# A change to a kernel

A Trainium2 kernel in raw Bass. Each change is traced through the code before it is run; then its result is given, and at the end why.

## The inputs

From the reference program:

~~~python
D_MODEL = 1024
BATCH = 1
SEQ = 512
DEPTH = 2
M_HEADS = 4
M_HEAD_DIM = 256
M_WIDTH = M_HEADS * M_HEAD_DIM
M_CHUNK = 128
CONV_WIDTH = 5
ATT_SLOTS = 8
ATT_HEAD_DIM = 64
ATT_PATTERNS = ((128, 1), (512, 4), (2048, 16))
N_PATTERNS = 3
ATT_HEADS = ATT_SLOTS * N_PATTERNS
ATT_WIDTH = ATT_HEADS * ATT_HEAD_DIM
ATT_OUT = ATT_SLOTS * ATT_HEAD_DIM
D_FF = -(-8 * D_MODEL // (3 * 256)) * 256
DN_ALPHA = (2 * DEPTH) ** 0.25
DN_BETA = (8 * DEPTH) ** -0.25
LN_EPS = 1e-5
NEG = -1e30
IN_SECTIONS = (2 * M_WIDTH, M_WIDTH, M_WIDTH, 4 * M_HEADS, 3 * ATT_WIDTH, 2 * D_MODEL)
N_IN = sum(IN_SECTIONS)
HEAD_DIM = 64
EPS = 1e-6
LRU_WIDTH = D_MODEL // 2
LRU_BLOCKS = 8
LRU_BLOCK = LRU_WIDTH // LRU_BLOCKS
LRU_CONV = 4
LRU_C = 8.0
SB_HEADS = 8
SB_WIDTH = SB_HEADS * HEAD_DIM
Q_BLOCK = 128
N_EVEN_SPLITS = 5
SWA_HEADS = D_MODEL // HEAD_DIM
SWA_KV_HEADS = 4
SWA_GROUP = SWA_HEADS // SWA_KV_HEADS
WINDOW = 128
D_FF_2 = 2816
FFN_CONV = 3
N_EVEN = (DEPTH + 1) // 2
def setup_inputs(seed=0):
    out = dict(first_inputs(seed))
    for name, value in second_inputs(seed + 1).items():
        if name != "x":
            out[name + "_2"] = value
    return out
def setup_inputs(seed=0):
    import zlib
    import numpy as np
    out = dict(_drawn_inputs(seed))
    spreads = {}
    factors = {'conv_w': 5.983,
     'conv_b': 64.0,
     'gn_w': 8.0,
     'b_ada': 5.513,
     'norm_mix_g_2': 8.0,
     'norm_ffn_g_2': 7.621,
     'ev_conv_b_2': 4.595,
     'ev_ba_2': 8.0,
     'ev_bx_2': 8.0,
     'ev_qn_g_2': 8.0,
     'ev_kn_g_2': 21.799,
     'od_qn_g_2': 24.319,
     'od_kn_g_2': 28.196,
     'od_sinks_2': 64.0,
     'ffn_conv_b_2': 8.0}
    for name, (base, spread) in spreads.items():
        noise = np.random.default_rng([zlib.crc32(name.encode()), seed]).standard_normal(out[name].shape)
        drawn = base * np.exp(spread * noise) if base else spread * noise
        out[name] = __import__('jax').numpy.asarray(drawn.astype(out[name].dtype))
    for name, factor in factors.items():
        out[name] = (out[name] * factor).astype(out[name].dtype)
    return out
~~~

## The kernel

This version passes the check below. Parts that the changes do not touch are left out, as marked.

~~~python
from contextlib import ExitStack
import numpy as np
import concourse.bass as bass
from concourse import mybir
from concourse.alu_op_type import AluOpType as ALU
F32 = mybir.dt.float32
F32R = mybir.dt.float32r
ACT = mybir.ActivationFunctionType
AX = mybir.AxisListType
S = 512
D = 1024
NT = D // 128
FF = 2816
FT = FF // 128
ALPHA = float(4 ** 0.25)
LN_EPS = 1e-5
# ... lines 17 to 20 left out
NRAW, NSPLIT, AHEAD = 5, 4, 3
CH = 1024
KB = 1024
BASE = 16512
# ... lines 25 to 60 left out
    at, plan = 0, {}
# ... lines 62 to 72 left out
    def rearrange(self, *_, **__):
        return self
# ... lines 75 to 85 left out
class Lane:
    def __init__(self, e, name, sems, count, at):
        self.e, self.name, self.sems, self.count, self.at, self.past = e, name, sems, count, at, {}
# ... lines 89 to 95 left out
    def wait_ge(self, sem, n):
        if n > self.past.get(sem, 0):
            self.past[sem] = n
            self.e.wait_ge(self.sems.get(sem), n)
    def prior(self):
        return self.name, self.count.get(self.name, 0)
    def af(self, o, i, f, *keys, **k):
        return self.e.activation(o, i, f, **k).then_inc(*self.done(*keys))
    def cp(self, o, i, *keys):
        if self.name == "act":
            return self.e.activation(o, i, ACT.Copy).then_inc(*self.done(*keys))
        return self.e.tensor_copy(o, i).then_inc(*self.done(*keys))
    def tt(self, o, a, b, op, *keys):
        return self.e.tensor_tensor(o, a, b, op).then_inc(*self.done(*keys))
    def ts(self, o, a, s1, s2, op0, op1, *keys):
        if s2 is None:
            return self.e.tensor_scalar(o, a, s1, None, op0).then_inc(*self.done(*keys))
        return self.e.tensor_scalar(o, a, s1, s2, op0, op1).then_inc(*self.done(*keys))
    def stt(self, o, a, s, b, op0, op1, *keys):
        return self.e.scalar_tensor_tensor(out=o, in0=a, scalar=s, in1=b, op0=op0, op1=op1).then_inc(*self.done(*keys))
    def recip(self, o, i, *keys):
        return self.e.reciprocal(o, i).then_inc(*self.done(*keys))
    def red(self, o, i, op, *keys, **k):
        return self.e.tensor_reduce(o, i, AX.X, op, **k).then_inc(*self.done(*keys))
# ... lines 120 to 126 left out
    def dma(self, o, i, sem, *keys):
        return self.e.dma_start(o, i).then_inc(*self.done(*keys, sem=sem, by=16))
    def mm(self, o, l, r, start, stop, *keys):
        m = self.e.matmul(o, l, r, start=start, stop=stop)
        return m.then_inc(*self.done(*keys)) if keys else m
# ... lines 132 to 134 left out
def program(nc, A, out, order):
# ... lines 136 to 138 left out
    lin_end = {} if dry else order["lin"]
# ... lines 140 to 142 left out
    def on(name, *key):
        return name, 0 if dry else known[name, key[0] if len(key) == 1 else key]
    def at(name, kb, shape, dt=F32, base=ARENA):
        if dry:
            return Null()
        n = names[name] = names.get(name, 0) + 1
        return nc.alloc_sbuf_tensor_at(f"{name}_{n}", list(shape), dt, offset=base + int(kb * KB))
# ... lines 150 to 153 left out
    his = [at(f"whi{i}", 20 + 4 * i, [128, CH], F32R, BASE) for i in range(NSPLIT)]
    los = [at(f"wlo{i}", 36 + 4 * i, [128, CH], F32R, BASE) for i in range(NSPLIT)]
    H = at("H", 52, [128, NT, S], F32, BASE)
    UH = at("UH", 68, [128, NT, S], F32R, BASE)
    UL = at("UL", 84, [128, NT, S], F32R, BASE)
# ... lines 159 to 164 left out
    AD = at("AD", cb, [128, 4, 48], F32, BASE)
    cb += 0.75
    SM = at("SM", cb, [128, 160], F32, BASE)
# ... lines 168 to 180 left out
    CS = SM[:, 0:16]
# ... lines 182 to 184 left out
    S1, B1, GB = (SM[:, 64 + 8 * i:72 + 8 * i] for i in range(3))
    EPS_LN, EPS_RMS, WARM = SM[:, 104:105], SM[:, 105:106], SM[:, 106:107]
    DN = SM[:, 120:128]
    def vec(name, i, j, n=1):
        a = plan[(name, i)][0] + j
        return VT[:, a:a + n]
    def ad(blk, j, t=0, n=8):
        return AD[:, blk, 8 * j + t:8 * j + t + n]
    PS = [Null()] * 8 if dry else [nc.psum_tensor(f"ps{i}", [128, 512], F32).__enter__() for i in range(8)]
    bank_out, turn = {}, {}
    LIN, LIN4, AUX, ADA = (0, 1), (0, 1, 2, 3), (4, 5, 6), (7,)
    def bank(p, group, key, *emptied_by):
        b = group[turn.get(group, 0) % len(group)]
        turn[group] = turn.get(group, 0) + 1
        for name, k in bank_out.get(b, ()):
            p.wait_ge(*on(name, k))
        bank_out[b] = emptied_by
        bank_of[key] = b
        return PS[b]
    def ps(key):
        return PS[bank_of.get(key, 0)]
    fed = {"pe": 0, "act": 0, "pool": 0, "fill": 0, "dfill": 0}
    def take(spec):
        i = fed["pe"]
        fed["pe"] += 1
        if dry:
            chunks.append(spec)
        assert chunks[i] == spec, (i, chunks[i], spec)
        return i
    rank = {}
    def split_slot(i):
        while len(rank) <= i:
            n = len(rank)
            rank[n] = 0 if n == 0 else rank[n - 1] + (1 if chunks[n - 1][0] else 0)
        return rank[i] % NSPLIT
    def landed(i):
        return f"w{i % NRAW}", 16 * (i // NRAW + 1)
    def sp_load(s, i):
        split, name, lay, k0, kn, c0, cw = chunks[i]
        if i >= NRAW:
            if chunks[i - NRAW][0]:
                s.wait_ge(*on("pool", "lo", i - NRAW))
            else:
                s.wait_ge(*on("dve", "acd", i - NRAW))
        src = A[name][lay][k0 * 128:(k0 + kn) * 128, c0:c0 + cw].rearrange("(t p) n -> p t n", p=128)
# ... lines 230 to 232 left out
    def act_split(a, upto):
        while fed["act"] < min(upto, len(chunks)):
            i = fed["act"]
            fed["act"] += 1
            if not chunks[i][0]:
                continue
            q, n = split_slot(i), chunks[i][4] * chunks[i][6]
            a.wait_ge(*landed(i))
            if q in free_after:
                a.wait_ge(*on("pe", "used", free_after[q]))
            free_after[q] = i
            a.cp(his[q][:, 0:n], raws[i % NRAW][:, 0:n], ("hi", i))
    def pool_split(g, upto):
        while fed["pool"] < min(upto, len(chunks)):
            i = fed["pool"]
            fed["pool"] += 1
            if not chunks[i][0]:
                continue
            q, n = split_slot(i), chunks[i][4] * chunks[i][6]
            g.wait_ge(*on("act", "hi", i))
            g.tt(los[q][:, 0:n], raws[i % NRAW][:, 0:n], his[q][:, 0:n].bitcast(F32), ALU.subtract, ("lo", i))
    def soon(*key):
        return lin_end[key] + 1 + AHEAD
    def pe_lin(p, jobs, KT, XH, XL, xw=None, group=LIN):
        banks = [bank(p, group, key, ev) for key, _, _, _, ev in jobs]
        for k0 in range(0, KT, 8):
            kn = min(8, KT - k0)
            cs = [take((True, name, lay, k0, kn, c0, 128)) for _, name, lay, c0, _ in jobs]
            for kt in range(kn):
                k = k0 + kt
                for job, i, o in zip(jobs, cs, banks):
                    q = split_slot(i)
                    wh, wl = (x[q][:, kt * 128:(kt + 1) * 128] for x in (his, los))
                    if kt == 0:
                        p.wait_ge(*on("act", "hi", i))
                    if xw:
                        p.wait_ge(*xw(k)[0])
                    p.mm(o[:, :], wh, XH[:, k, :], k == 0, False)
                    if kt == 0:
                        p.wait_ge(*on("pool", "lo", i))
                    p.mm(o[:, :], wl, XH[:, k, :], False, False)
                    if xw:
                        p.wait_ge(*xw(k)[1])
                    if kt < kn - 1:
                        p.mm(o[:, :], wh, XL[:, k, :], False, False)
                    else:
                        p.mm(o[:, :], wh, XL[:, k, :], False, k == KT - 1, ("used", i), job[0])
                        lin_end[job[0]] = i
    def pe_rows(p, key, name, lay, c0, blocks, group, emptied_by, XH, XL, xw, between=None):
        banks = [bank(p, group, key + (i,), emptied_by[i]) for i in range(len(blocks))]
        for k0 in range(0, NT, 2):
            i = take((True, name, lay, k0, 2, c0, 512))
            q = split_slot(i)
            p.wait_ge(*on("act", "hi", i))
            for kt in range(2):
                k = k0 + kt
                wh, wl = (x[q][:, kt * 512:(kt + 1) * 512] for x in (his, los))
                if xw:
                    p.wait_ge(*xw(k)[0])
                    p.wait_ge(*xw(k)[1])
                for b, ((cols, m), bk) in enumerate(zip(blocks, banks)):
                    o = bk[0:m, :]
                    p.mm(o, XH[:, k, cols], wh, k == 0, False)
                    if kt == 0 and b == 0:
                        p.wait_ge(*on("pool", "lo", i))
                    p.mm(o, XH[:, k, cols], wl, False, False)
                    end = kt == 1 and b == len(blocks) - 1
                    ks = ([("used", i)] if end else []) + ([key + (b,)] if k == NT - 1 else [])
                    p.mm(o, XL[:, k, cols], wh, False, k == NT - 1, *ks)
# ... lines 302 to 314 stand in the diff
            return
        p.wait_ge(*on("dve", "acc", u))
        o = bank(p, ADA, ("adr", u), ("dve", ("ad", u)))
# ... lines 318 to 333 stand in the diff
                w = raws[i % NRAW][:, kt * 512:(kt + 1) * 512]
                k = CS[:, 8 * (blk // 2) + 2 * n + kt:8 * (blk // 2) + 2 * n + kt + 1]
                ks = [("acd", i)] if kt else []
                if n + kt == 0:
                    v.ts(ACC[:, :], w, k, None, ALU.mult, None)
                else:
                    v.wait_ge(*v.prior())
                    v.stt(ACC[:, :], w, k, ACC[:, :], ALU.mult, ALU.add, *ks, *([("acc", u)] if n == 3 and kt else []))
            return
        v.wait_ge(*on("pe", "adr", u))
        if blk > 1:
            v.wait_ge(*on("dve", "vt", "all"))
        v.tt(AD[:, blk, 4 * q:4 * q + 4], ps(("adr", u))[:, 0:4],
             vec("b_ada" if blk < 2 else "ada_b_2", blk % 2, 4 * q, 4), ALU.add, ("ad", u))
    def wait_ada(v, blk, *js):
        for j in js:
            v.wait_ge(*on("dve", "ad", 12 * blk + 2 * j + 1))
# ... lines 351 to 356 stand in the diff
            for i in range(n):
                a, _ = plan[(name, i)]
                if nr == 1:
                    for x in range(2):
                        s.dma(rows[a % 128:a % 128 + 1, a // 128, 64 * x:64 * x + 64], A[name], sem, "all")
                    continue
                if name in ("c", "c_2", "ev_ba_2", "ev_bx_2", "ev_lam_2"):
                    src = A[name].rearrange("a (r p) -> (a r) p", p=128)
                elif name in ("conv_w", "ffn_conv_w_2", "ev_conv_w_2"):
                    src = A[name][i].rearrange("a (r p) -> (a r) p", p=128)
                else:
                    src = A[name][i].rearrange("(r p) -> r p", p=128)
                r = 0
                while r < nr:
                    t, q = divmod(a + r, 128)
                    m = min(nr - r, 128 - q)
                    s.dma(rows[q:q + m, t, :], src[r:r + m, :], sem, "all")
                    r += m
    def sp_program(s):
# ... lines 376 to 384 stand in the diff
                    s.dma(BG[:, j:j + 1], A["b_gates"][j].rearrange("(a b) -> a b", b=1), "misc", "all")
# ... lines 386 to 400 stand in the diff
                     *([("xt", kt)] if b == 3 else []))
    def dve_start(v):
        v.memset(EPS_LN, LN_EPS)
# ... lines 404 to 463 stand in the diff
            n = min(4, ngrp - t0)
            o = bank(p, AUX, ("vt", t0), ("dve", ("vt", t0)))
            for t in range(n):
                p.tr(o[:, t * 128:(t + 1) * 128], rows[:, t0 + t, :], ident, *([("vt", t0)] if t == n - 1 else []))
        o = bank(p, AUX, "skb", ("dve", "skb"))
        p.wait_ge(*on("misc", "all"))
        p.mm(o[:, 0:16], CO[0:1, C_ONE:C_ONE + 128], SK, True, True, "skb")
    def dve_vectors(v):
        for t0 in range(1, ngrp, 4):
            n = min(4, ngrp - t0)
            v.wait_ge(*on("pe", "vt", t0))
            v.cp(VT[:, t0 * 128:(t0 + n) * 128], ps(("vt", t0))[:, 0:n * 128], ("vt", t0), ("vt", "all"))
        v.wait_ge(*on("pe", "skb"))
        v.cp(SKB, ps("skb")[:, 0:16], "skb")
        lam = vec("ev_lam_2", 0, 0, 4)
        v.wait_ge(*on("dve", "vt", "all"))
        v.stt(C8, lam, -1.0, lam, ALU.mult, ALU.min, "c8a")
        v.ts(LM, lam, -1.0, 0.0, ALU.mult, ALU.max)
        for i, (vn, sc) in enumerate((("ev_qn_g_2", 0.125), ("ev_kn_g_2", 1.0),
                                      ("od_qn_g_2", 0.125), ("od_kn_g_2", 1.0))):
            v.ts(QG[:, i:i + 1], vec(vn, 0, 0, 1), sc, None, ALU.mult, None, "qg")
# ... lines 485 to 489 left out
    def dve_decay(v):
        v.wait_ge(*on("act", "c8b"))
        v.tt(C8, C8, LM, ALU.add)
        v.wait_ge(*v.prior())
        v.ts(C8, C8, 8.0, None, ALU.mult, None, "c8")
# ... lines 495 to 499 left out
    def lo_lane(nid, kt):
        return "pool" if nid != "n0" and kt in (1, 3, 5) else "dve"
    def xu(nid):
        return lambda k: (on("act", "uh", nid, k), on(lo_lane(nid, k), "ul", nid, k))
    def dve_lo(v, nid, kt, sq):
        if lo_lane(nid, kt) == "dve":
            v.wait_ge(*on("act", "uh", nid, kt))
            v.tt(UL[:, kt, :], sq[kt % 2][:, :], UH[:, kt, :].bitcast(F32), ALU.subtract, ("ul", nid, kt))
    def pool_lo(g, nid):
        sq = norm_tiles(nid)[0]
        for kt in (1, 3, 5):
            g.wait_ge(*on("act", "uh", nid, kt))
            g.tt(UL[:, kt, :], sq[kt % 2][:, :], UH[:, kt, :].bitcast(F32), ALU.subtract, ("ul", nid, kt))
    def pe_norm_ln(p, nid, mod):
        sq = norm_tiles(nid)[0]
        o = bank(p, AUX, ("var", nid), ("act", ("sd", nid)))
        for kt in range(NT):
            p.wait_ge(*on("act", "sqr", nid, kt))
            p.mm(o[:, :], ones, sq[kt % 2][:, :], kt == 0, kt == NT - 1, ("tot", nid, kt))
# ... lines 519 to 523 left out
    def dve_norm_ln(v, nid, rid, g, b, keep, mod, scaled_before):
        sq, R = norm_tiles(nid)
        if scaled_before:
            v.wait_ge(*on("act", "Hs", scaled_before, NT - 1))
# ... lines 528 to 537 left out
        for kt in range(NT):
            v.wait_ge(*on("dve", "H", rid, kt))
# ... lines 540 to 549 left out
        for kt in range(NT + 1):
# ... lines 551 to 559 left out
    def act_norm_ln(a, nid, mod):
        sq, R = norm_tiles(nid)
        for kt in range(NT):
# ... lines 563 to 577 left out
        for kt in range(NT):
            a.wait_ge(*on("dve", "s", nid, kt))
            a.cp(UH[:, kt, :], sq[kt % 2][:, :], ("uh", nid, kt))
    def act_scaled(a, nid, kt, keep):
        a.wait_ge(*on("dve", "gb", nid))
        a.wait_ge(*on("dve", "s", nid, kt))
        a.af(H[:, kt, :], H[:, kt, :], ACT.Identity, ("Hs", nid, kt), scale=keep, bias=GB[:, kt:kt + 1])
    def act_warm(a):
        a.wait_ge(*on("dve", "eps"))
        a.wait_ge(*a.prior())
        a.af(WARM, EPS_LN, ACT.Sqrt)
    def dve_norm_rms(v, nid, g, mod):
        sq, R = norm_tiles(nid)
# ... lines 591 to 598 left out
        for kt in range(NT + 1):
# ... lines 600 to 609 left out
    def act_norm_rms(a, nid, squares):
        sq, R = norm_tiles(nid)
# ... lines 612 to 615 left out
        for kt in range(NT):
# ... lines 617 to 622 left out
    def pe_residual(p, rid, name, lay, KT, XH, XL, xw, sums, emptied_by=None, fill=False):
        sq, part = sum_tiles(rid)
# ... lines 625 to 633 left out
        p.wait_ge(*on("dve", "part", rid, NT - 2))
        p.mm(o[:, :], ones, part[:, :], True, False)
        if sums == "means":
            p.wait_ge(*on("dve", "H", rid, NT - 1))
            p.mm(o[:, :], ones, H[:, NT - 1, :], False, True, ("sum", rid))
        else:
            p.wait_ge(*on("act", "sq", rid, NT - 1))
            p.mm(o[:, :], ones, sq[(NT - 2) % 2][:, :], False, True, ("sum", rid))
    def dve_residual(v, rid, gate, sums, kept, fill=False):
        sq, part = sum_tiles(rid)
        for m in range(NT):
# ... lines 645 to 648 left out
            v.stt(H[:, m, :], ps((rid, m))[:, :], gate[:, m:m + 1], H[:, m, :], ALU.mult, ALU.add, ("H", rid, m))
# ... lines 650 to 652 left out
            elif sums == "squares" and 0 < m < NT - 1:
                v.wait_ge(*v.prior())
                v.wait_ge(*on("act", "sq", rid, m))
                v.tt(part[:, :], part[:, :], sq[(m - 1) % 2][:, :], ALU.add, ("part", rid, m))
    def act_residual(a, rid, sums, chunks_to):
        if sums != "turned":
            act_warm(a)
        sq, part = sum_tiles(rid)
        for m in range(NT):
            act_split(a, chunks_to(m))
            if sums == "squares":
                if m > 2:
                    a.wait_ge(*on("dve", "part", rid, m - 2))
                a.wait_ge(*on("dve", "H", rid, m))
                a.af(part[:, :] if m == 0 else sq[(m - 1) % 2][:, :], H[:, m, :], ACT.Square, ("sq", rid, m))
            elif sums == "turned" and m:
# ... lines 669 to 671 left out
    OT = at("OT", 68, [128, 4, D], F32, BASE)
    stores = {3: (0, 4), 5: (4, 6), 6: (6, 7), 7: (7, 8)}
    def pe_turned(p, rid, kt):
        o = bank(p, AUX, ("ot", kt), ("act", ("ot", kt)))
        p.wait_ge(*on("dve", "H", rid, kt))
        for b in range(4):
            p.tr(o[:, b * 128:(b + 1) * 128], H[:, kt, b * 128:(b + 1) * 128], ident, *([("ot", kt)] if b == 3 else []))
# ... lines 679 to 681 left out
    def sp_store(s):
        dst = out[0].rearrange("(b p) d -> p b d", p=128)
        for kt in stores:
            c = slice(128 * stores[kt][0], 128 * stores[kt][1])
            s.wait_ge(*on("act", "ot", kt))
            s.dma(dst[:, :, c], OT[:, :, c], "out", "all")
        s.wait_ge(*on("out", "all"))
    att = []
    for _ in range(2):
        T = dict(YBH=at("YBH", 0, [128, 4, S], F32R), YBL=at("YBL", 8, [128, 4, S], F32R),
                 NUM=at("NUM", 16, [128, 3, 4, S]), VA=[at(f"VA{i}", 40 + 10 * i, [128, 5, 512]) for i in range(2)],
                 qk=ring("qk", 60, 4, 640), sx=ring("sx", 70, 3, 1024), pt=ring("pt", 82, 2, 1024),
                 ND0=at("ND0", 90, [128, 1024]), RR=at("RR", 70, [8, 3, 2, S]), MI=at("MI", 82, [8, 2, S]))
        att.append(T)
    A_LIN, A_SC, A_TR, A_PV = (0, 1), (2, 3), (4, 5), (6,)
    def v_blocks(g):
        if g:
            return [(slice(q, S, 4), 128) for q in range(4)]
        return ([(slice(0, 64), 64)] + [(slice(64 + 128 * i, 192 + 128 * i), 128) for i in range(3)]
                + [(slice(448, 512), 64)])
    def p_jobs(g):
        if g:
            return [(b, 0, 128, b) for b in range(4)]
        return [(0, 64, 64, 0), (0, 128, 128, 1), (1, 0, 128, 1), (1, 128, 128, 2),
                (2, 0, 128, 2), (2, 128, 128, 3), (3, 0, 128, 3), (3, 128, 64, 4)]
    def qk_tile(P, which):
        g, j = divmod(P, 4)
        return 4112 + 1536 * which + g * 512 + j * 128
    def copy_lane(n, half):
# ... lines 711 to 716 stand in the diff
            bl = v_blocks(g)
            pe_rows(p, ("V", lay, g), "w_in", lay, 4112 + 3072 + g * 512, bl, (0, 1, 2, 3) if g else (0, 1, 2, 3, 4),
                    [(v_lane(i), ("VA", lay, g, i)) for i in range(len(bl))], UH, UL, xw)
# ... lines 720 to 730 stand in the diff
                v_rows(g + 1, None)
            if n < 22:
                qk(n // 2 + 1, n % 2)
            if n < 24:
                W, po, P = 256 if g == 0 else 128, 64 * (n % 2), n // 2
                q, k = T["qk"][2 * (P % 2)], T["qk"][2 * (P % 2) + 1]
                for w in range(2):
                    p.wait_ge(*on("act", "qk", lay, P, w))
                if g == 0:
                    p.wait_ge(*on("pool", "pad", lay))
                nb = 2 if g == 0 else 1
                os = [bank(p, A_SC, ("sc", lay, n, i), ("dve", ("sc", lay, n, i))) for i in range(nb)]
                for b in range(4):
                    c0 = b * W % 512
                    p.mm(os[b * W // 512][:, c0:c0 + W], q[po:po + 64, b * 128:(b + 1) * 128],
                         k[po:po + 64, b * 128:b * 128 + W], True, True,
                         *([("sc", lay, n, b * W // 512)] if (b + 1) * W % 512 == 0 else []))
            if 0 < n < 25:
# ... lines 749 to 753 left out
                for half in range(len(jobs) // 4):
                    o = bank(p, A_TR, ("tr", lay, m, half), (copy_lane(m, half), ("pt", lay, m, half)))
                    for i in range(4):
                        b, c0, w, _ = jobs[4 * half + i]
                        p.tr(o[0:w, i * 128:(i + 1) * 128], sc[:, b * W + c0:b * W + c0 + w], ident,
                             *([("tr", lay, m, half)] if i == 3 else []))
            if n > 1:
# ... lines 761 to 765 left out
                if m % 8 == 0:
                    for i in range(len(v_blocks(gm))):
                        p.wait_ge(*on(v_lane(i), "VA", lay, gm, i))
                if m % 2 == 0:
                    pv = bank(p, A_PV, ("pv", lay, m // 2), ("act", ("NUM", lay, m // 2)))
                po = 64 * (m % 2)
                for i, (b, c0, w, vb) in enumerate(jobs):
                    p.mm(pv[po:po + 64, b * 128:(b + 1) * 128], T["VA"][gm % 2][0:w, vb, hm * 64:(hm + 1) * 64],
                         pt[0:w, i * 128:(i + 1) * 128], gm > 0 or i % 2 == 0, gm > 0 or i % 2 == 1,
                         *([("pv", lay, m)] if i == len(jobs) - 1 else []))
            pe_fill(p)
    def copy_pt(e, lay, m, half):
# ... lines 778 to 785 left out
        elif half == 0:
# ... lines 787 to 791 left out
    def copy_v(e, lay, g):
        for i, (_, m) in enumerate(v_blocks(g)):
            if v_lane(i) == e.name:
                if g == 2:
                    e.wait_ge(*on("pe", "pv", lay, 7))
                e.wait_ge(*on("pe", "V", lay, g, i))
                e.cp(att[lay]["VA"][g % 2][0:m, i, :], ps(("V", lay, g, i))[0:m, :], ("VA", lay, g, i))
    def act_attention(a, lay, scaled):
        T = att[lay]
        def qk(P, which):
            g = P // 4
            act_split(a, soon("qk", lay, P, which))
            t, o = T["qk"][2 * (P % 2) + which], ps(("qk", lay, P, which))
            if P > 1:
                a.wait_ge(*on("pe", "sc", lay, 2 * P - 3, 1 if 2 * P - 3 < 8 else 0))
            a.wait_ge(*on("pe", "qk", lay, P, which))
            if which and g == 0:
                a.cp(t[:, 64:576], o[:, :], ("qk", lay, P, which))
                return
            src = o[:, :] if g == 0 else o[:, :].rearrange("p (m r) -> p r m", r=4)
            dst = t[:, 0:512] if g == 0 else t[:, 0:512].rearrange("p (r m) -> p r m", r=4)
            a.af(dst, src, ACT.Copy, ("qk", lay, P, which), scale=1.0 if which else 0.125)
        for c in range(4):
            act_split(a, soon("V", lay, 0, "c", c))
        copy_v(a, lay, 0)
        if lay == 0:
            act_vectors(a)
        qk(0, 0)
        qk(0, 1)
        for n in range(26):
            g = n // 8
            if n % 8 == 5 and g < 2:
                for c in range(4):
                    act_split(a, soon("V", lay, g + 1, "c", c))
                copy_v(a, lay, g + 1)
            if n < 22:
                qk(n // 2 + 1, n % 2)
            if 0 < n < 25:
                for half in range(len(p_jobs((n - 1) // 8)) // 4):
                    if copy_lane(n - 1, half) == "act":
                        copy_pt(a, lay, n - 1, half)
            if n < 24:
                h, sc, W = n % 8, T["sx"][n % 3], 256 if g == 0 else 128
                a.wait_ge(*on("dve", "mx", lay, n))
                for b in range(4):
                    a.af(sc[:, b * W:(b + 1) * W], sc[:, b * W:(b + 1) * W], ACT.Exp,
                         *([("ex", lay, n)] if b == 3 else []),
                         bias=ST[:, g, 0, b, h:h + 1], accum_out=ST[:, g, 1, b, h:h + 1])
            if n > 1 and n % 2:
                P = (n - 2) // 2
                g2, j = divmod(P, 4)
# ... lines 843 to 851 left out
    def dve_attention(v, lay):
# ... lines 853 to 856 left out
        for n in range(26):
            g, h = divmod(n, 8)
# ... lines 859 to 862 left out
            if n < 24:
# ... lines 864 to 868 left out
                if g == 0:
                    for i in range(2):
                        c = slice(512 * i, 512 * i + 512)
                        v.wait_ge(*on("pe", "sc", lay, n, i))
                        v.stt(sc[:, c], T["ND0"][:, c], sl, ps(("sc", lay, n, i))[:, :], ALU.mult, ALU.add,
# ... lines 874 to 910 left out
    def copy_sums(e, lay, kd):
        RR = att[lay]["RR"]
        for g in range(3):
            o = ps(("tt", lay, g, kd))
            e.wait_ge(*on("pe", "tt", lay, g, kd))
            src = o[0:8, :] if g == 0 else o[0:8, :].rearrange("p (r m) -> p r m", r=4)
# ... lines 917 to 974 left out
    for _ in range(2):
        T = dict(VM=at("VM", 46, [128, 4, D]), G4=at("G4", 62, [4, 4, S]), Z16=at("Z16", 40, [128, S]),
                 ONE=at("ONE", 42, [4, S]), RT=at("RT", 86, [4, 4, S]), NR=at("NR", 86, [4, 2, S]),
                 mq=[at(f"mq{i}", 70 + 2 * i, [128, S]) for i in range(6)], YA=at("YA", 16, [128, NT, S]),
                 PD=[at("PF", 32, [128, 1280]), at("PB", 37, [128, 1280])],
                 xr=[at(f"xr{i}", 42 + 2 * i, [128, S]) for i in range(2)],
                 PX=[at("PX0", 82, [128, 384]), at("PX1", 94, [128, 384])],
# ... lines 982 to 1001 left out
    def pe_item(p, lay, x):
# ... lines 1003 to 1005 left out
        if x[0] == "mq":
            _, h, i = x
# ... lines 1008 to 1011 left out
    def pe_mlstm(p, lay):
# ... lines 1013 to 1015 left out
        for half in range(2):
# ... lines 1017 to 1020 left out
            if half == 0:
                p.wait_ge(*on("dve", "ge", lay))
                o = bank(p, (4, 5, 6), ("cl", lay), ("dve", ("cl", lay)))
                for r in range(4):
                    src = (T["G4"][:, 0, :], T["G4"][:, 2, :], T["RT"][:, 0, :], T["RT"][:, 1, :])[r]
# ... lines 1026 to 1030 left out
        for it in range(5):
            h = it - 1
            for sub in range(4):
# ... lines 1034 to 1064 left out
                if it < 4 and sub > 1:
                    d = sub - 2
                    p.wait_ge(*on("dve", "PD", lay, it, 3, d))
                    for b in range(4):
                        for half in range(2):
                            p.wait_ge(*on(v_lane(b), "VM", lay, half, b))
# ... lines 1071 to 1078 left out
                    if d:
                        o = bank(p, M_AUX, ("dn", lay, it), ("act", ("dn", lay, it)))
                        for e in range(2):
                            p.wait_ge(*on("pool", "px", lay, it, e))
                            for tb in range(4):
                                f = tb * 128 if e else (tb - 1) * 128
                                w = (0, BO[3] + 384)[e]
                                src = T["PD"][e][:, w:w + 128] if tb == (0, 3)[e] else T["PX"][e][:, f:f + 128]
# ... lines 1087 to 1089 left out
    def act_mlstm(a, lay):
# ... lines 1091 to 1093 left out
        a.wait_ge(*on("misc", "all"))
# ... lines 1095 to 1132 left out
        for it in range(5):
# ... lines 1134 to 1194 left out
    def taps(v, q, key, n, mid, w, b, last):
        o = ps(key)
        v.ts(q[:, 0:S], o[:, :], w(mid), b, ALU.mult, ALU.add)
        ks = [k for k in range(n) if k != mid]
# ... lines 1199 to 1203 left out
    def dve_mlstm(v, lay):
# ... lines 1205 to 1246 left out
        def diagonal(h, t):
            sb, d = divmod(t, 2)
            c0, c1, _ = span(d, sb)
# ... lines 1250 to 1271 left out
        for it in range(5):
            h = it - 1
            for sub in range(4):
# ... lines 1275 to 1304 left out
                if it < 4 and sub < 2:
                    ts = range(4 * sub, 4 * sub + 4)
# ... lines 1307 to 1319 left out
    def pool_mlstm(g, lay):
# ... lines 1321 to 1327 left out
        for it in range(4):
            for sub in range(4):
                if m_items(it, sub):
                    pool_split(g, lin_end[m_item_key(lay, m_items(it, sub))] + AHEAD)
                if sub < 2:
                    for t in range(4 * sub, 4 * sub + 4):
                        sb, d = divmod(t, 2)
                        c0, c1, _ = span(d, sb)
# ... lines 1336 to 1338 left out
                if sub == 1:
                    for d in range(2):
                        P, X = T["PD"][d], T["PX"][d]
# ... lines 1342 to 1351 left out
    for _ in range(2):
# ... lines 1353 to 1358 left out
    def pe_gating(p, lay):
        T, A = gt[lay], att[lay]
# ... lines 1361 to 1377 left out
    def xs(lay):
# ... lines 1379 to 1465 left out
    def pe_ffn(p, f, nid):
        T = ff[f]
        n1, n2, _ = T["names"]
# ... lines 1469 to 1557 left out
    def pe_even(p, nid):
# ... lines 1559 to 1564 left out
        def gates(i):
            p.wait_ge(*on("dve", "xr", i))
            p.wait_ge(*on("bd", "all"))
# ... lines 1568 to 1603 left out
        for h in range(8):
# ... lines 1605 to 1615 left out
            if h == 0:
                for b in range(4):
                    p.wait_ge(*on(v_lane(b), "EV", b))
# ... lines 1619 to 1626 left out
    def act_even(a):
        a.wait_ge(*on("pool", "bd"))
        for w, wn in enumerate(("ev_wa_2", "ev_wx_2")):
            for par in range(2):
                src = A[wn][0].rearrange("(t x) k j -> x k t j", x=2)[par]
# ... lines 1632 to 1714 left out
                e.cp(EV["V"][:, b, :], ps(("EV", b))[:, :], ("EV", b))
# ... lines 1716 to 1815 left out
    def pe_odd(p, nid):
# ... lines 1817 to 1820 left out
        cs = [take((True, "od_w_in_2", 0, 4 * i, 4, 1280, 256)) for i in range(2)]
        for b in range(4):
            o = bank(p, LIN4, ("OV", b), (v_lane(b), ("OV", b)))
            for k in range(NT):
                i, n, c = cs[k // 4], k % 4, slice(128 * b, 128 * b + 128)
                wh, wl = (x[split_slot(i)][:, n * 256:(n + 1) * 256] for x in (his, los))
                if b == 0 and n == 0:
                    p.wait_ge(*on("act", "hi", i))
                p.mm(o[:, 0:256], UH[:, k, c], wh, k == 0, False)
                if b == 0 and n == 0:
                    p.wait_ge(*on("pool", "lo", i))
                p.mm(o[:, 0:256], UH[:, k, c], wl, False, False)
                ks = ([("OV", b)] if k == 7 else []) + ([("used", i)] if b == 3 and n == 3 else [])
# ... lines 1834 to 1844 left out
        for n in range(19):
# ... lines 1846 to 1851 left out
            if n < 16:
                i, po, kv = n // 2, 64 * (n % 2), n // 4
                p.wait_ge(*on("dve", "hk", "q", i // 4, i % 4))
                p.wait_ge(*on("kd", "all"))
                os = [bank(p, (0, 1), ("os", n, x), ("dve", ("os", n, x))) for x in range(2)]
# ... lines 1857 to 1869 left out
            if n >= 3:
                m = n - 3
                i, po, kv, pt = m // 2, 64 * (m % 2), m // 4, T["pt"][m % 2]
                if m == 0:
                    for b in range(4):
                        p.wait_ge(*on(v_lane(b), "OV", b))
# ... lines 1876 to 1905 left out
                a.cp(T["V"][:, b, :], ps(("OV", b))[:, 0:256], ("OV", b))
# ... lines 1907 to 1949 left out
    def dve_odd(v):
# ... lines 1951 to 1955 left out
                v.cp(T["V"][:, b, :], ps(("OV", b))[:, 0:256], ("OV", b))
        v.wait_ge(*on("pe", "OV", 3))
        v.cp(T["V"][:, 3, :], ps(("OV", 3))[:, 0:256], ("OV", 3))
# ... lines 1959 to 1962 left out
        for n in range(19):
            if n == 4:
                dve_head_scale(v, ("q", 1), [T["QT"][:, 4 + i, :] for i in range(4)], QG[:, 2:3])
            if n < 16:
# ... lines 1967 to 1969 left out
                if n == 0:
                    v.wait_ge(*on("mk", "all"))
                for x in range(2):
                    c = slice(512 * x, 512 * x + 512)
                    v.wait_ge(*on("pe", "os", n, x))
                    v.tt(sc[:, c], ps(("os", n, x))[:, :], T["MK"][:, c], ALU.add, ("os", n, x))
# ... lines 1976 to 1981 left out
            if 1 <= n < 17:
# ... lines 1983 to 1989 left out
                for b in range(4):
                    c = slice(b * 256, (b + 1) * 256)
                    v.ts(sc[:, c], sc[:, c], dn[:, b:b + 1], None, ALU.mult, None, *([("on", m)] if b == 3 else []))
# ... lines 1993 to 2000 left out
            if n >= 3 and (n - 3) % 2:
                i = (n - 3) // 2
                v.wait_ge(*on("act", "oyh", i))
                v.tt(T["YL"][:, i, :], ps(("opv", i))[:, :], T["YH"][:, i, :].bitcast(F32), ALU.subtract, ("oyl", i))
    def pool_odd(g, after):
# ... lines 2006 to 2008 left out
        for i in range(2):
            pool_split(g, soon("ok", i))
        pool_split(g, soon("ov"))
        for i in range(8):
            pool_split(g, soon("oq", i))
    def last(rid):
        return on("pe", (rid, NT - 1))
    def mod_of(nid):
        return {"n1": (0, 4, 3), "n2": (1, 1, 0), "n3": (1, 4, 3), "n5": (2, 1, 0), "n6": (2, 4, 3), "n7": (3, 1, 0),
                "n8": (3, 4, 3)}[nid]
    def tensor(e):
        p = Lane(e, "pe", sems, count, at_)
        pe_start(p)
        for lay in range(2):
# ... lines 2023 to 2026 left out
            pe_residual(p, f"r{n}", "w_out", lay, NT, gt[lay]["SH"], gt[lay]["SL"], xs(lay), "means",
# ... lines 2028 to 2036 left out
        pe_residual(p, "r5", "ffn_w_down_2", 0, FT, ff[2]["GH"], ff[2]["GL"], xg(2), "squares", ("act", ("sd", "n7")), True)
        pe_odd(p, "n7")
        pe_residual(p, "r6", "od_w_out_2", 0, NT, OD["YH"], OD["YL"], xo, "squares", ("act", ("sd", "n8")))
        pe_ffn(p, 3, "n8")
        pe_residual(p, "r7", "ffn_w_down_2", 1, FT, ff[3]["GH"], ff[3]["GL"], xg(3), "turned", None, True)
    def scalar(e):
        a = Lane(e, "act", sems, count, at_)
        act_start(a)
        for lay in range(2):
            n = 2 * lay
            for kt in range(NT):
# ... lines 2048 to 2054 stand in the diff
            act_norm_ln(a, f"n{n + 1}", True)
            act_ffn(a, lay, lambda kt: act_scaled(a, f"n{n + 1}", kt, ALPHA))
            act_residual(a, f"r{n + 1}", "means", lambda m: soon(f"r{n + 1}", m))
            act_norm_ln(a, f"n{n + 2}", lay == 0)
        act_norm_rms(a, "n5", ("ton", "n4", NT - 1))
        act_even(a)
        act_residual(a, "r4", "squares", lambda m: soon("r4", m))
        act_norm_rms(a, "n6", ("sum", "r4"))
        act_ffn(a, 2, None)
        act_residual(a, "r5", "squares", lambda m: soon("r5", m))
        act_norm_rms(a, "n7", ("sum", "r5"))
# ... lines 2066 to 2070 left out
    def vector(e):
        v = Lane(e, "dve", sems, count, at_)
        dve_start(v)
        for lay in range(2):
# ... lines 2075 to 2081 left out
            dve_residual(v, f"r{n}", ad(lay, 2), "means", lambda m: on("act", "Hs", h, m), True)
            dve_norm_ln(v, f"n{n + 1}", f"r{n}", vec("ln1_g", lay, 0, 8), vec("ln1_b", lay, 0, 8), ALPHA,
                        mod_of(f"n{n + 1}"), "n2" if lay else None)
            dve_ffn(v, lay)
            h1 = f"n{n + 1}"
            dve_residual(v, f"r{n + 1}", ad(lay, 5), "means", lambda m: on("act", "Hs", h1, m), True)
            dve_norm_ln(v, f"n{n + 2}", f"r{n + 1}", vec("ln2_g", lay, 0, 8), vec("ln2_b", lay, 0, 8),
                        1.0 if lay else ALPHA, None if lay else mod_of("n2"), f"n{n + 1}")
        dve_norm_rms(v, "n5", vec("norm_mix_g_2", 0, 0, 8), mod_of("n5"))
        dve_even(v)
        dve_residual(v, "r4", ad(2, 2), "squares", lambda m: on("dve", "Hn", m))
        dve_norm_rms(v, "n6", vec("norm_ffn_g_2", 0, 0, 8), mod_of("n6"))
        dve_ffn(v, 2)
        dve_residual(v, "r5", ad(2, 5), "squares", lambda m: on("dve", "H", "r4", m), True)
        dve_norm_rms(v, "n7", vec("norm_mix_g_2", 1, 0, 8), mod_of("n7"))
        dve_odd(v)
        dve_residual(v, "r6", ad(3, 2), "squares", lambda m: on("dve", "H", "r5", m))
        dve_norm_rms(v, "n8", vec("norm_ffn_g_2", 1, 0, 8), mod_of("n8"))
        dve_ffn(v, 3)
        dve_residual(v, "r7", ad(3, 5), "turned", lambda m: on("dve", "H", "r6", m), True)
    def gpsimd(e):
        g = Lane(e, "pool", sems, count, at_)
        pool_start(g)
        for lay in range(2):
            n = 2 * lay
            pool_attention(g, lay, f"n{n}", last("r1") if lay else on("pe", "xt", NT - 1))
# ... lines 2108 to 2153 left out
def kernel(**inputs):
# ... lines 2155 to 2159 left out
    arrays, A = {}, {}
    consts = dict(zip(("const", "nd0", "swa"), shape_constants()))
    for name in _INS + list(consts):
        a = consts[name] if name in consts else _np.ascontiguousarray(inputs[name])
        arrays[f"in_{name}"] = a
        A[name] = nc.dram_tensor(f"in_{name}", a.shape, _mybir.dt.from_np(a.dtype), kind="ExternalInput").ap()
# ... lines 2166 to 2170 left out
~~~

## The check

Each version is built for the chip and then run in the instruction-level simulator with its race detector on. The run must end, and the outputs must be finite and agree with the reference within bounds. A version can fail by a data race, a semaphore race, a deadlock, NaN or inf, wrong values, a read of memory that it has not written, or a refusal by the build. The simulator fills memory that was never written with NaN and refuses most reads of bytes that still belong to an earlier tile.

## Change 1, to the kernel above

~~~diff
--- before.py
+++ after.py
@@ -302,13 +302,15 @@
             lin_end[key + ("c", k0 // 2)] = i
             if between:
                 between(k0 // 2)
+    FILL = [3, 1] + list(range(4, 48))
     def unit_of(u):
         return u // 12, u % 12
     def pe_fill(p):
-        u, n = divmod(fed["fill"], 5)
+        at, n = divmod(fed["fill"], 5)
         fed["fill"] += 1
-        if u >= 48:
+        if at >= len(FILL):
             return
+        u = FILL[at]
         blk, q = unit_of(u)
         if n < 4:
             ada_chunk[u, n] = take((False, ("w_ada", "ada_w_2")[blk // 2], blk % 2, 2 * n, 2, 512 * q, 512))
@@ -318,16 +320,17 @@
         for m in range(4):
             p.mm(o[:, m:m + 1], ACC[:, m * 128:(m + 1) * 128], onec, True, True, *([("adr", u)] if m == 3 else []))
     def dve_fill(v):
-        u, n = divmod(fed["dfill"], 5)
+        at, n = divmod(fed["dfill"], 5)
         fed["dfill"] += 1
-        if u >= 48:
+        if at >= len(FILL):
             return
+        u = FILL[at]
         blk, q = unit_of(u)
         if n < 4:
             i = ada_chunk[u, n]
             v.wait_ge(*landed(i))
-            if u and n == 0:
-                v.wait_ge(*on("pe", "adr", u - 1))
+            if at and n == 0:
+                v.wait_ge(*on("pe", "adr", FILL[at - 1]))
             if n == 0:
                 v.wait_ge(*on("act", "cs", blk // 2))
             for kt in range(2):
@@ -351,6 +354,7 @@
     rows = at("rows", 0, [128, ngrp, 128])
     X0 = at("X0", 8, [128, 4, D])
     sqt = at("sqt", 24, [128, D])
+    W0 = [at(f"W0_{i}", 28 + 16 * i, [128, NT, 512]) for i in range(2)]
     ncol = SM[:, 128:136]
     def vec_loads(s, some, sem):
         for name, nr, n in some:
@@ -376,9 +380,13 @@
         s.wait_ge(*on("pool", "rows"))
         vec_loads(s, VECS[:3], "v0")
         s.dma(CO[:, :], A["const"], "const", "all")
+        for b in range(4):
+            s.dma(X0[:, b, :], A["x"][0][128 * b:128 * b + 128, :], "x", b)
+        for i, q in enumerate(FIRST):
+            for c in range(4):
+                src = A["w_ada"][0][256 * c:256 * c + 256, 512 * q:512 * q + 512].rearrange("(t p) n -> p t n", p=128)
+                s.dma(W0[i][:, 2 * c:2 * c + 2, :], src, f"u{i}", c)
         for i in range(len(chunks)):
-            if i == NRAW:
-                s.dma(X0[:, :, :], A["x"][0].rearrange("(b p) d -> p b d", p=128), "x", "all")
             if i == 17:
                 vec_loads(s, VECS[3:], "v1")
                 for j in range(2):
@@ -386,15 +394,22 @@
                 s.dma(SK, A["od_sinks_2"], "misc", "all")
             sp_load(s, i)
         sp_store(s)
+    FIRST = (2, 0)
     def pe_start(p):
         p.wait_ge(*on("const", "all"))
         p.wait_ge(*on("v0", "all"))
-        o = bank(p, AUX, "vt0", ("dve", ("vt", 0)))
+        o = bank(p, (0,), "vt0", ("dve", ("vt", 0)))
         p.tr(o[:, 0:128], rows[:, 0, :], ident, "vt0")
-        for _ in range(20):
-            pe_fill(p)
+        p.wait_ge(*on("act", "cs", 0))
+        for i, q in enumerate(FIRST):
+            os = [bank(p, (0, 1, 2, 3, 4, 5, 6, 7), ("adf", q, m), ("dve", ("adf", q, m))) for m in range(4)]
+            for k in range(NT):
+                p.wait_ge(*on(f"u{i}", k // 2))
+                for m in range(4):
+                    p.mm(os[m][:, 0:1], W0[i][:, k, m * 128:(m + 1) * 128], CS[:, k:k + 1], k == 0, k == NT - 1,
+                         *([("adf", q, m)] if k == NT - 1 else []))
         for kt in range(NT):
-            o = bank(p, (0, 1, 2, 3, 4, 5, 6), ("xt", kt), ("act", ("Hs", "n0", kt)))
+            o = bank(p, (0, 1, 2, 3), ("xt", kt), ("act", ("xh", kt)))
             p.wait_ge(*on("dve", "xn", 3))
             for b in range(4):
                 p.tr(o[:, b * 128:(b + 1) * 128], X0[:, b, kt * 128:(kt + 1) * 128], ident,
@@ -404,60 +419,78 @@
         v.memset(EPS_RMS, RMS_EPS, "eps")
         v.wait_ge(*on("pe", "vt0"))
         v.cp(VT[:, 0:128], ps("vt0")[:, 0:128], ("vt", 0))
-        for n in range(20):
-            dve_fill(v)
-            b, part = divmod(n - 7, 3)
-            if not 0 <= b < 4:
-                continue
-            xb, m, r = X0[:, b, :], ncol[:, b:b + 1], ncol[:, 4 + b:5 + b]
-            if part == 0:
-                v.wait_ge(*on("x", "all"))
-                v.red(m, xb, ALU.add)
-                v.wait_ge(*v.prior())
-                v.ts(m, m, 1.0 / D, None, ALU.mult, None)
-                v.wait_ge(*v.prior())
-                v.ts(xb, xb, m, None, ALU.subtract, None, ("xc", b))
-            elif part == 1:
-                v.wait_ge(*on("act", "xv", b))
-                v.ts(r, r, 1.0 / D, LN_EPS, ALU.mult, ALU.add, ("xe", b))
-            else:
-                v.wait_ge(*on("act", "xs", b))
-                v.recip(r, r)
-                v.wait_ge(*v.prior())
-                v.ts(xb, xb, r, None, ALU.mult, None, ("xn", b))
-        wait_ada(v, 0, 0, 1)
-        v.ts(S1, ad(0, 1), 1.0, None, ALU.add, None)
+        for b in range(4):
+            xb, m = X0[:, b, :], ncol[:, b:b + 1]
+            v.wait_ge(*on("x", b))
+            v.red(m, xb, ALU.add)
+            v.wait_ge(*v.prior())
+            v.ts(m, m, 1.0 / D, None, ALU.mult, None)
+            v.wait_ge(*v.prior())
+            v.ts(xb, xb, m, None, ALU.subtract, None, ("xc", b))
+        r = ncol[:, 4:8]
+        v.wait_ge(*on("act", "xv", 3))
+        v.ts(r, r, 1.0 / D, LN_EPS, ALU.mult, ALU.add, "xe")
+        v.wait_ge(*on("act", "xs"))
+        v.recip(r, r)
         v.wait_ge(*v.prior())
+        for b in range(4):
+            v.ts(X0[:, b, :], X0[:, b, :], ncol[:, 4 + b:5 + b], None, ALU.mult, None, ("xn", b))
+        for q in FIRST:
+            for m in range(4):
+                v.wait_ge(*on("pe", "adf", q, m))
+                v.tt(AD[:, 0, 4 * q + m:4 * q + m + 1], ps(("adf", q, m))[:, 0:1], vec("b_ada", 0, 4 * q + m), ALU.add,
+                     ("adf", q, m), ("ad", q))
         sq = norm_tiles("n0")[0]
         for kt in range(NT + 1):
+            if kt % 4 == 0 and kt < NT:
+                if kt:
+                    v.wait_ge(*on("dve", "ad", 3))
+                    v.wait_ge(*on("dve", "ad", 1))
+                else:
+                    v.wait_ge(*v.prior())
+                v.ts(S1[:, kt:kt + 4], ad(0, 1, kt, 4), 1.0, None, ALU.add, None)
+                v.wait_ge(*v.prior())
             if kt < NT:
                 if kt > 1:
                     v.wait_ge(*on("act", "uh", "n0", kt - 2))
                     v.wait_ge(*on("dve", "ul", "n0", kt - 2))
-                v.wait_ge(*on("pe", "xt", kt))
-                v.ts(sq[kt % 2][:, :], ps(("xt", kt))[:, :], S1[:, kt:kt + 1], ad(0, 0, kt, 1), ALU.mult, ALU.add,
-                     ("s", "n0", kt))
+                v.wait_ge(*on("act", "xh", kt))
+                v.ts(sq[kt % 2][:, :], H[:, kt, :], S1[:, kt:kt + 1], ad(0, 0, kt, 1), ALU.mult, ALU.add, ("s", "n0", kt))
             if kt:
                 dve_lo(v, "n0", kt - 1, sq)
+            if kt < 4:
+                for _ in range(3 if kt == 3 else 2):
+                    dve_fill(v)
+                if kt == 3:
+                    dve_fill(v)
     def act_start(a):
         a.wait_ge(*on("dve", "vt", 0))
         for i, cn in enumerate(("c", "c_2")):
             a.af(CS[:, 8 * i:8 * i + 8], vec(cn, 0, 0, 8), ACT.Silu, ("cs", i))
+        act_warm(a)
         for b in range(4):
-            r = ncol[:, 4 + b:5 + b]
             a.wait_ge(*on("dve", "xc", b))
-            a.af(sqt[:, :], X0[:, b, :], ACT.Square, ("xv", b), accum_out=r)
-            a.wait_ge(*on("dve", "xe", b))
-            a.af(r, r, ACT.Sqrt, ("xs", b))
-        act_split(a, 16 + AHEAD)
+            a.af(sqt[:, :], X0[:, b, :], ACT.Square, ("xv", b), accum_out=ncol[:, 4 + b:5 + b])
+        a.wait_ge(*on("dve", "xe"))
+        a.af(ncol[:, 4:8], ncol[:, 4:8], ACT.Sqrt, "xs")
+        for kt in range(NT):
+            a.wait_ge(*on("pe", "xt", kt))
+            a.cp(H[:, kt, :], ps(("xt", kt))[:, :], ("xh", kt))
+            if kt == 1:
+                act_split(a, lin_end["V", 0, 0, "c", 1] + 1)
         sq = norm_tiles("n0")[0]
         for kt in range(NT):
+            if kt == 4:
+                act_split(a, lin_end["V", 0, 0, "c", 3] + 1)
             a.wait_ge(*on("dve", "s", "n0", kt))
             a.cp(UH[:, kt, :], sq[kt % 2][:, :], ("uh", "n0", kt))
-            a.af(H[:, kt, :], ps(("xt", kt))[:, :], ACT.Copy, ("Hs", "n0", kt), scale=ALPHA)
+    def act_first_scaled(a, kt):
+        a.wait_ge(*on("dve", "s", "n0", kt))
+        a.wait_ge(*on("act", "xh", kt))
+        a.af(H[:, kt, :], H[:, kt, :], ACT.Copy, ("Hs", "n0", kt), scale=ALPHA)
     def pool_start(g):
         g.memset(rows[:, :, :], 0.0, "rows")
-        pool_split(g, 16 + AHEAD)
+        pool_split(g, lin_end["V", 0, 0, "c", 3] + 1)
     def pe_vectors(p):
         p.wait_ge(*on("v1", "all"))
         for t0 in range(1, ngrp, 4):
@@ -711,6 +744,42 @@
         return ("act", "dve")[(half + n % 2) % 2]
     def v_lane(i):
         return ("act", "dve")[i % 2]
+    def pe_first(p, lay, nid):
+        bl = v_blocks(0)
+        vb = [bank(p, (0, 1, 2, 3, 4), ("V", lay, 0, i), (v_lane(i), ("VA", lay, 0, i))) for i in range(len(bl))]
+        qb = [bank(p, (5, 6), ("qk", lay, 0, w), ("act", ("qk", lay, 0, w))) for w in range(2)]
+        there = xu(nid)
+        for c in range(4):
+            i = take((True, "w_in", lay, 2 * c, 2, 4112 + 3072, 512))
+            lin_end["V", lay, 0, "c", c] = i
+            if c % 2 == 0:
+                qc = [take((True, "w_in", lay, 2 * c, 4, qk_tile(0, w), 128)) for w in range(2)]
+            for kt in range(2):
+                k = 2 * c + kt
+                p.wait_ge(*there(k)[0])
+                p.wait_ge(*there(k)[1])
+                p.wait_ge(*on("act", "hi", i))
+                p.wait_ge(*on("pool", "lo", i))
+                wh, wl = (x[split_slot(i)][:, kt * 512:(kt + 1) * 512] for x in (his, los))
+                for b, ((cols, m), bk) in enumerate(zip(bl, vb)):
+                    o = bk[0:m, :]
+                    p.mm(o, UH[:, k, cols], wh, k == 0, False)
+                    p.mm(o, UH[:, k, cols], wl, False, False)
+                    ks = ([("used", i)] if kt and b == len(bl) - 1 else []) + ([("V", lay, 0, b)] if k == NT - 1 else [])
+                    p.mm(o, UL[:, k, cols], wh, False, k == NT - 1, *ks)
+                for w in range(2):
+                    j, n = qc[w], k % 4
+                    p.wait_ge(*on("act", "hi", j))
+                    p.wait_ge(*on("pool", "lo", j))
+                    wh, wl = (x[split_slot(j)][:, n * 128:(n + 1) * 128] for x in (his, los))
+                    p.mm(qb[w][:, :], wh, UH[:, k, :], k == 0, False)
+                    p.mm(qb[w][:, :], wl, UH[:, k, :], False, False)
+                    ks = ([("used", j)] if n == 3 else []) + ([("qk", lay, 0, w)] if k == NT - 1 else [])
+                    p.mm(qb[w][:, :], wh, UL[:, k, :], False, k == NT - 1, *ks)
+                    lin_end["qk", lay, 0, w] = j
+            if lay == 0 and c == 1:
+                for _ in range(10):
+                    pe_fill(p)
     def pe_attention(p, lay, nid):
         T = att[lay]
         def v_rows(g, xw):
@@ -720,11 +789,9 @@
         def qk(P, which):
             pe_lin(p, [(("qk", lay, P, which), "w_in", lay, qk_tile(P, which), ("act", ("qk", lay, P, which)))],
                    NT, UH, UL)
-        v_rows(0, xu(nid))
+        pe_first(p, lay, nid)
         if lay == 0:
             pe_vectors(p)
-        qk(0, 0)
-        qk(0, 1)
         for n in range(26):
             g, h = divmod(n, 8)
             if n % 8 == 5 and g < 2:
@@ -2048,7 +2115,7 @@
                 a.wait_ge(*on("act", "uh", f"n{n}", kt))
                 a.wait_ge(*on(lo_lane(f"n{n}", kt), "ul", f"n{n}", kt))
             a.dma(att[lay]["ND0"][:, :], A["nd0"], "nd0", ("lay", lay))
-            act_attention(a, lay, (lambda kt: act_scaled(a, "n2", kt, ALPHA)) if lay else None)
+            act_attention(a, lay, (lambda kt: act_scaled(a, "n2", kt, ALPHA)) if lay else (lambda kt: act_first_scaled(a, kt)))
             act_mlstm(a, lay)
             act_gating(a, lay)
             act_residual(a, f"r{n}", "means", lambda m: soon(f"r{n}", m))
~~~

### Trace

1. The diff in order:
   - `FILL` reorders the ada units to 3, 1, 4..47 and changes the previous-unit wait.
   - `W0` adds two 16 KiB tiles at arena 28 and 44.
   - SP loads X0 in four parts (sem "x", b), then W0 (sems `u0`, `u1`).
   - `pe_start` puts vt0 in bank 0, units 2 and 0 as matmuls over banks 0..7, and xt in banks 0..3.
   - `dve_start` regroups the norm, forms S1 by halves and spreads ten `dve_fill` calls over kt 0..3.
   - `act_start` copies xt to H and splits weights in two parts. ALPHA moves to `act_first_scaled`.
   - `pool_start` has a new limit.
   - `pe_first` interleaves V (banks 0..4), qk (banks 5, 6) and ten `pe_fill` calls.
   - `pe_attention` and `scalar` call the new pieces.

2. Space and ownership of W0. [128, 8, 512] float32 is 8*512*4 = 16384 bytes, so W0_0 spans arena 28..44 KiB and W0_1 spans 44..60. X0 spans 8..24 and sqt 24..28, so neither touches W0. VA0 (40..50) and VA1 (50..60) lie over W0. The first VA write, in `copy_v`, follows `e.wait_ge(*on("pe", "V", lay, g, i))`. That PE count comes after every `adf` count, and the Trainium skill's TensorE page says matmuls complete in program order. The overlap closes.

3. Are all bytes of W0 loaded before use? Chunk c fills k = 2c, 2c+1, and PE waits `on(f"u{i}", k // 2)`. For k = 0 this is c = 0, for k = 5 c = 2, for k = 7 c = 3. Closed. The operands are float32 SBUF inputs with a one-column output in PSUM, each m in its own bank, so no group's start clears another's bits.

4. Columns of AD. Unit 2 writes 4*2+m = 8..11, which is `ad(0, 1, 0, 4)`; unit 0 writes 0..3. S1[0:4] at kt = 0 reads 8..11 after `v.prior()`. S1[4:8] at kt = 4 reads 12..15, written by unit 3, and the shifts 4..7 come from unit 1. Both are waited for by `("ad", 3)` and `("ad", 1)`. The indices agree.

5. Start banks. vt0 takes bank 0, emptied by `("vt", 0)`; adf q=2 takes 0..3 and q=0 takes 4..7. xt 0 takes bank 0 and waits for dve `adf 2 0`. xt 4 waits for act `xh 0`. ACT copies xh 0 and 1, then splits chunks up to lin_end c1 + 1, then copies the rest. Nothing here depends on later DVE work.

6. Chunk numbers from `pe_first`: V c0 = 0, qk w0 = 1, qk w1 = 2, V c1 = 3. The fills take 4..7 (unit 3) and 8..11 (unit 1). Then V c2 = 12, qk = 13 and 14, V c3 = 15. `act_split` to 4 covers chunks 0..3 in split slots 0..3. Chunk 4 loads freely, chunk 5 waits for pool `lo 0`, 6 for `lo 1` and 7 for `lo 2`; none needs a PE `used` count. The chunks of unit 3 therefore land.

7. Does the spread of the DVE fills fit the place of the PE fills? `divmod(fed["dfill"], 5)` numbers the calls. At kt = 0 come calls 0 and 1 (n = 0, 1). At kt = 1 come calls 2 and 3 (n = 2, 3), the last giving `("acc", 3)`. At kt = 2 come calls 4 and 5. Call 4 has n = 4, skips the `n < 4` block and executes `v.wait_ge(*on("pe", "adr", u))` with u = 3.

8. When does PE give `("adr", 3)`? In the fifth `pe_fill`. The ten calls stand under `if lay == 0 and c == 1`, after the `for kt in range(2)` loop of c = 1. That loop covers k = 2 and 3, and each k first does `p.wait_ge(*there(k)[0])` and `p.wait_ge(*there(k)[1])`. `xu("n0")` makes the second wait `on("dve", "ul", "n0", k)`, since `lo_lane` returns "dve" for n0.

9. Which UL slices has DVE signalled at call 4? `dve_lo(v, "n0", kt - 1, sq)` stands before the fills in the same trip: kt = 1 gives ul 0 and kt = 2 gives ul 1. ul 2 comes only at kt = 3 and ul 3 only at kt = 4, both after call 4. PE runs c = 0 (k = 0, 1), enters c = 1 and stops at k = 2 on `ul 2`. DVE stops at kt = 2 on `adr 3`.

10. Can another path supply the count? `on` returns the recorded value of each counter, and `wait_ge` needs at least that value. The PE counter moves only on PE instructions, and every instruction up to `adr 3` sits behind the k = 2 wait. `ul 2` is a DVE instruction behind the DVE wait. `Lane.wait_ge` skips a wait only if a value as high was already awaited. No earlier DVE wait on PE reaches `adr 3`; the last is for `("adf", 0, 3)`. Each queue is in order, and the sequencer does not pass a wait. The cycle is closed: DVE call 4 → PE adr 3 → PE k = 2 → DVE ul 2 → DVE call 4.

11. The other engines then stop behind it. ACT gets through uh 2, since s 2 was issued, but uh 3 needs s 3 at kt = 3. The Pool runs out at chunk 12, whose load waits for `acd 7` (met) but whose hi copy comes only after uh 3. No engine breaks the cycle.

12. A second place: `pe_vectors` takes AUX banks 4, then 5. Bank 5 is now to be emptied by act `("qk", 0, 0, 0)`, which ACT issues after `act_vectors`. DVE gives `c8a` only after pe `skb`. The body of `act_vectors` is left out; if it waits for `c8a`, this is another cycle, later than the first.

13. `act_first_scaled` waits for `s` and `xh` before overwriting H, so the DVE read of H is ordered before it. The sq slots keep their waits on uh kt-2 and ul kt-2. Both close.

14. Weighing: the cycle of steps 7 to 10 rests on printed lines only and does not depend on timing. It comes early, in the first attention block, before any output. No race was found ahead of it. The forecast is a deadlock between DVE at kt = 2 and PE at k = 2.

Verdict before the run: it deadlocks (chance of passing: 3 in 100).

### Result

The version failed with a semaphore race.

~~~text
SemaphoreRace: DVE (I-20503) waits for semaphore $111 x_done >= 16, which can be met by SP (I-26614) (incremented it to 16) and also by SP (I-26617) (incremented it to 64): on hardware the wait may pass after either.
~~~

## Trying a fix

DVE waits for block 0, `x_done >= 16`, but SP has four X0 loads in flight on that semaphore. I-26614 brings 16, I-26617 brings 64; nothing orders the last increment after the wait or the first load. `s.dma(X0[:, b, :], ...` brought this in, and `u0`, `u1` repeat it. Step 3 missed it. Each load needs its own semaphore. Steps 7 to 10 also hold: adr 3 and adr 1 sit behind ul 3. The PE fills must follow c = 0; they then become chunks 3 to 10 and V c1 chunk 11, so ACT's early split must end at chunk 2, since chunk 11 needs `acd 6`. Bank 5 waits for ACT's qk copy behind `act_vectors`, which likely waits for `c8a`; the qk copies should precede it.

~~~diff
--- before.py
+++ after.py
@@ -382,9 +382,9 @@
         s.dma(CO[:, :], A["const"], "const", "all")
         for b in range(4):
-            s.dma(X0[:, b, :], A["x"][0][128 * b:128 * b + 128, :], "x", b)
+            s.dma(X0[:, b, :], A["x"][0][128 * b:128 * b + 128, :], f"xq{b}", "all")
         for i, q in enumerate(FIRST):
             for c in range(4):
                 src = A["w_ada"][0][256 * c:256 * c + 256, 512 * q:512 * q + 512].rearrange("(t p) n -> p t n", p=128)
-                s.dma(W0[i][:, 2 * c:2 * c + 2, :], src, f"u{i}", c)
+                s.dma(W0[i][:, 2 * c:2 * c + 2, :], src, f"u{i}{c}", "all")
         for i in range(len(chunks)):
             if i == 17:
@@ -405,5 +405,5 @@
             os = [bank(p, (0, 1, 2, 3, 4, 5, 6, 7), ("adf", q, m), ("dve", ("adf", q, m))) for m in range(4)]
             for k in range(NT):
-                p.wait_ge(*on(f"u{i}", k // 2))
+                p.wait_ge(*on(f"u{i}{k // 2}", "all"))
                 for m in range(4):
                     p.mm(os[m][:, 0:1], W0[i][:, k, m * 128:(m + 1) * 128], CS[:, k:k + 1], k == 0, k == NT - 1,
@@ -422,5 +422,5 @@
         for b in range(4):
             xb, m = X0[:, b, :], ncol[:, b:b + 1]
-            v.wait_ge(*on("x", b))
+            v.wait_ge(*on(f"xq{b}", "all"))
             v.red(m, xb, ALU.add)
             v.wait_ge(*v.prior())
@@ -478,5 +478,5 @@
             a.cp(H[:, kt, :], ps(("xt", kt))[:, :], ("xh", kt))
             if kt == 1:
-                act_split(a, lin_end["V", 0, 0, "c", 1] + 1)
+                act_split(a, lin_end["V", 0, 0, "c", 0] + 3)
         sq = norm_tiles("n0")[0]
         for kt in range(NT):
@@ -778,5 +778,5 @@
                     p.mm(qb[w][:, :], wh, UL[:, k, :], False, k == NT - 1, *ks)
                     lin_end["qk", lay, 0, w] = j
-            if lay == 0 and c == 1:
+            if lay == 0 and c == 0:
                 for _ in range(10):
                     pe_fill(p)
@@ -882,8 +882,8 @@
             act_split(a, soon("V", lay, 0, "c", c))
         copy_v(a, lay, 0)
+        qk(0, 0)
+        qk(0, 1)
         if lay == 0:
             act_vectors(a)
-        qk(0, 0)
-        qk(0, 1)
         for n in range(26):
             g = n // 8
~~~

Each X0 and W0 load now has its own semaphore, so a count of 16 has one source. PE reaches adr 3 after ul 1, which precedes DVE call 4; adr 1 needs only `acc 1` from call 8. ACT splits chunk 11 after uh 3, when `acd 6` is met. Bank 5 is emptied before `act_vectors`. The risks are nine more semaphores, left-out lane bodies whose waits may close another cycle, and a race the first stop hid. Chance of passing: 66 in 100.

The patched version failed with a data race.

~~~text
RaceCondition: Single-core race (core 0)
WRITE(sqt_1_75) without proper synchronization with prior op WRITE(sqt_1_75) which is Activation instruction #4, but this WRITE is only synchronized with Activation instructions through #2.
Prior Instruction I-16807 : ACT Activation wait:S[dve_done]>=6 out=[dt.float32@sqt_1_75_set:[[1024, 128], [1, 1024]], dt.float32@SM_1_68_set+132:[[160, 128], [1, 1]]] in=[dt.float32@X0_1_74_set:[[4096, 128], [1, 1024]], 0, 1, 0] func=ActivationFunctionType.Square  update:S[act_done]++1
Current Instruction I-16809 : ACT Activation wait:S[dve_done]>=9 out=[dt.float32@sqt_1_75_set:[[1024, 128], [1, 1024]], dt.float32@SM_1_68_set+133:[[160, 128], [1, 1]]] in=[dt.float32@X0_1_74_set+1024:[[4096, 128], [1, 1024]], 0, 1, 0] func=ActivationFunctionType.Square  update:S[act_done]++1
~~~

### A second try, on top of the first

The first try's fault is gone: the semaphore race no longer shows, and a data race that it hid does. The build got past its stop; whether the fill order holds is not yet shown. Both instructions in the message are ACT's Squares in `act_start`: I-16807 is b = 0 (`X0`, ACT instruction 4), I-16809 is b = 1 (offset 1024). Both write the whole of `sqt`. Between them ACT waits only for `dve_done` 9, that is `("xc", 1)`, which follows just ACT instruction 2. Before the change `("xe", b)`, behind DVE's wait for `("xv", b)`, stood between them; the change moved that wait after the loop. The repair must order each Square after the one before. `a.prior()` does it without restoring DVE's round trips. The other printed writes that the change added go to separate columns or keep their waits.

~~~diff
--- before.py
+++ after.py
@@ -471,4 +471,5 @@
         for b in range(4):
             a.wait_ge(*on("dve", "xc", b))
+            a.wait_ge(*a.prior())
             a.af(sqt[:, :], X0[:, b, :], ACT.Square, ("xv", b), accum_out=ncol[:, 4 + b:5 + b])
         a.wait_ge(*on("dve", "xe"))
~~~

Each Square now waits for ACT's completed count, so writes to `sqt` are ordered. The wait names only earlier ACT instructions and adds no counted update, so it cannot close a cycle or shift a count. What remains is what this stop hid: the fill order of the first try, the overlap of W0 with tiles placed in left-out lines, and the left-out bodies of `act_vectors`, `dve_attention` and `pool_attention`. Chance of passing: 70 in 100.

The patched version passed the check.

The run confirms that the patched version builds, ends and agrees with the reference; it was not run on a chip. Private semaphores cure the load race, and `a.prior()` cures the race on `sqt`, though its wait at b = 0 is not needed. The moved fills, the shorter early split and the moved `act_vectors` were not tested alone; the last rests on a guess at left-out lines. One sentence of the second try is wrong: `("xc", 1)` follows no ACT instruction, since DVE waits for none before it; the order through ACT instruction 2 comes from ACT's own `a.wait_ge(*a.prior())` in `act_warm`. No printed line reads `sqt`, so as far as those lines show, the added order changes no value; it orders the two writes that the check named.

## Why change 1 failed

A count says which load has landed only if no other load in flight can supply it. The rule is in the message and in the Trainium skill's DMA page: up to 16 SDMA engines finish independently, and two DMAs in flight on one semaphore let a wait pass before the earlier one has landed, with stale partitions observed on trn2. A chip could therefore reduce block 0 on stale rows. The old kernel had one load of all X0 with one "all" wait, so only the full total mattered.

The second fault has another rule. Two ACT writes to the same bytes need an order that a wait or an explicit drain proves, and of ACT's own instructions a wait on another engine proves only what that engine had awaited, directly or through another engine's waits. Here `("xc", b)` did not follow the preceding Square. The old loop's wait for `("xe", b)` did. The check rests this on the waits alone, not on the order in which ACT's instructions stand.

The trace in hindsight. Step 3 went wrong. It asked whether W0 is loaded before use, matched `on(f"u{i}", k // 2)` to chunk c and wrote "Closed". That took a count of 16*(c+1) as proof that load c had landed. No step traced the `"x", b` loads or DVE's `on("x", b)` at all. The printed `by=16` in `dma`, the shared name and the absence of an SP wait between the four loads showed the race. No step followed the writes to `sqt` either: step 2 gave its place, not its order. Step 14's "No race was found ahead of it" rested on those gaps, although both races come before the cycle: DVE's waits for the X0 loads and ACT's Squares precede the `xh` copies that DVE awaits before its first fill.

The cycle of steps 7 to 10 recounts correctly, but no run reached it. The patched version lacks it, with the ten PE fills after c = 0 and ACT's early split ending at chunk 2. Step 12's suspicion stays open, not run. The patched version places `qk(0, 0)` and `qk(0, 1)` before `act_vectors`, which removes the bank 5 part.

To carry over. When a change splits one DMA into several on the same semaphore, check every wait for less than the total of the loads that may be in flight. Such a wait does not show which load has landed, unless the increments that it does not count are ordered after the wait or after those that it counts. When a change moves a wait out of a loop, check what it ordered there, repeated writes to a scratch tile included.
